# Depthwise-convolution taps moved onto VectorE with a new schedule, and the stick-breaking suffix sums moved to split float32r matmuls

A Trainium2 kernel in raw Bass, reviewed for correctness before it was run.

## The reference

~~~python
import jax, jax.numpy as jnp
from jax import lax
import numpy as np
D_MODEL = 2048
BATCH = 1
SEQ = 256
DEPTH = 1
N_META = 16
D_ATTN = D_MODEL // 2
N_HEADS_SB = 16
HEAD_DIM_SB = D_ATTN // N_HEADS_SB
D_POOL = D_MODEL // 4
POOL_WINDOWS = (2, 4, 8, 16)
N_POOL_GROUPS = len(POOL_WINDOWS)
POOL_GROUP_DIM = D_POOL // N_POOL_GROUPS
D_CONV = D_MODEL // 4
CONV_WIDTH = 31
D_MIX = D_ATTN + D_POOL + D_CONV
D_IN_PROJ = 3 * D_ATTN + D_POOL + 2 * D_CONV
D_FF = ((8 * D_MODEL + 3 * 256 - 1) // (3 * 256)) * 256
BLOCK_Q = 128
EPS = 1e-6
kernel_name = "hybrid_stickbreak_pool_conformer_trunk"
def rmsnorm(x, g):
    xf = x.astype(jnp.float32)
    y = xf * lax.rsqrt(jnp.mean(xf * xf, axis=-1, keepdims=True) + EPS)
    return (y * g.astype(jnp.float32)).astype(x.dtype)
def layernorm(x, g, b):
    xf = x.astype(jnp.float32)
    mu = jnp.mean(xf, axis=-1, keepdims=True)
    var = jnp.mean(jnp.square(xf - mu), axis=-1, keepdims=True)
    y = (xf - mu) * lax.rsqrt(var + EPS)
    return (y * g.astype(jnp.float32) + b.astype(jnp.float32)).astype(x.dtype)
def stick_breaking_attention(q, k, v):
    b, l, h, dh = q.shape
    pad = (-l) % BLOCK_Q
    padw = ((0, 0), (pad, 0), (0, 0), (0, 0))
    qf = jnp.pad(q.astype(jnp.float32) * (dh ** -0.5), padw)
    kf = jnp.pad(k.astype(jnp.float32), padw)
    vf = jnp.pad(v.astype(jnp.float32), padw)
    lp = l + pad
    n_blocks = lp // BLOCK_Q
    key_pos = jnp.arange(lp) - pad
    def one_block(i):
        q_blk = lax.dynamic_slice_in_dim(qf, i * BLOCK_Q, BLOCK_Q, axis=1)
        q_pos = i * BLOCK_Q + jnp.arange(BLOCK_Q) - pad
        z = jnp.einsum('bqhd,bkhd->bhqk', q_blk, kf)
        mask = (key_pos[None, :] < q_pos[:, None]) & (key_pos[None, :] >= 0)
        log_not_beta = jnp.where(mask, -jax.nn.softplus(z), 0.0)
        later = lax.cumsum(log_not_beta, axis=3, reverse=True) - log_not_beta
        weights = jnp.where(mask, jnp.exp(jax.nn.log_sigmoid(z) + later), 0.0)
        return jnp.einsum('bhqk,bkhd->bqhd', weights, vf)
    out = lax.map(one_block, jnp.arange(n_blocks))
    out = jnp.moveaxis(out, 0, 1).reshape(b, lp, h, dh)[:, pad:]
    return out.astype(v.dtype)
def multiscale_pool(u, w_pool, pool_scale):
    b, l, _ = u.shape
    uf = u.astype(jnp.float32)
    cs = jnp.pad(jnp.cumsum(uf, axis=1), ((0, 0), (1, 0), (0, 0)))
    t = jnp.arange(l)
    groups = []
    for g, w in enumerate(POOL_WINDOWS):
        lo, hi = g * POOL_GROUP_DIM, (g + 1) * POOL_GROUP_DIM
        start = jnp.maximum(t + 1 - w, 0)
        csg = cs[:, :, lo:hi]
        window_sum = csg[:, 1:] - csg[:, start]
        count = (t + 1 - start).astype(jnp.float32)[None, :, None]
        groups.append(window_sum / count - uf[:, :, lo:hi])
    pooled = jnp.stack(groups, axis=2)
    mixed = jnp.einsum('blgc,gcd->blgd', pooled, w_pool.astype(jnp.float32))
    mixed = mixed.reshape(b, l, D_POOL) * pool_scale.astype(jnp.float32)
    return mixed.astype(u.dtype)
def conformer_conv(u_glu, w_dw, b_dw, ln_g, ln_b, w_pw):
    a, gate = jnp.split(u_glu, 2, axis=-1)
    u = a * jax.nn.sigmoid(gate)
    y = lax.conv_general_dilated(
        u, w_dw[:, None, :].astype(u.dtype), window_strides=(1,),
        padding=[(CONV_WIDTH - 1, 0)],
        dimension_numbers=('NWC', 'WIO', 'NWC'),
        feature_group_count=D_CONV) + b_dw
    y = layernorm(y, ln_g, ln_b)
    y = jax.nn.silu(y)
    return y @ w_pw
def setup_inputs(seed: int = 0) -> dict:
    key = jax.random.key(seed)
    ks = jax.random.split(key, 20)
    f32 = jnp.float32
    def nrm(k, shape, scale):
        return jax.random.normal(k, shape, f32) * scale
    def gain(k, shape):
        return 1.0 + 0.05 * jax.random.normal(k, shape, f32)
    return {
        "x": nrm(ks[0], (BATCH, SEQ, D_MODEL), 1.0),
        "meta_tokens": nrm(ks[1], (N_META, D_MODEL), 1.0),
        "pre_mix_g": gain(ks[2], (DEPTH, D_MODEL)),
        "w_in": nrm(ks[3], (DEPTH, D_MODEL, D_IN_PROJ), D_MODEL ** -0.5),
        "w_pool": nrm(ks[4], (DEPTH, N_POOL_GROUPS, POOL_GROUP_DIM, POOL_GROUP_DIM), POOL_GROUP_DIM ** -0.5),
        "pool_scale": gain(ks[5], (DEPTH, D_POOL)),
        "w_dw": nrm(ks[6], (DEPTH, CONV_WIDTH, D_CONV), CONV_WIDTH ** -0.5),
        "b_dw": nrm(ks[7], (DEPTH, D_CONV), 0.02),
        "conv_ln_g": gain(ks[8], (DEPTH, D_CONV)),
        "conv_ln_b": nrm(ks[9], (DEPTH, D_CONV), 0.02),
        "w_pw": nrm(ks[10], (DEPTH, D_CONV, D_CONV), D_CONV ** -0.5),
        "mix_out_g": gain(ks[11], (DEPTH, D_MIX)),
        "w_out": nrm(ks[12], (DEPTH, D_MIX, D_MODEL), D_MIX ** -0.5),
        "post_mix_g": gain(ks[13], (DEPTH, D_MODEL)),
        "pre_ffn_g": gain(ks[14], (DEPTH, D_MODEL)),
        "w_gate": nrm(ks[15], (DEPTH, D_MODEL, D_FF), D_MODEL ** -0.5),
        "w_up": nrm(ks[16], (DEPTH, D_MODEL, D_FF), D_MODEL ** -0.5),
        "w_down": nrm(ks[17], (DEPTH, D_FF, D_MODEL), D_FF ** -0.5),
        "post_ffn_g": gain(ks[18], (DEPTH, D_MODEL)),
    }
def reference(x, meta_tokens, pre_mix_g, w_in, w_pool, pool_scale, w_dw, b_dw,
              conv_ln_g, conv_ln_b, w_pw, mix_out_g, w_out, post_mix_g,
              pre_ffn_g, w_gate, w_up, w_down, post_ffn_g):
    b = x.shape[0]
    meta = jnp.broadcast_to(meta_tokens[None].astype(x.dtype), (b, N_META, D_MODEL))
    h = jnp.concatenate([meta, x], axis=1)
    l = h.shape[1]
    splits = [D_ATTN, 2 * D_ATTN, 3 * D_ATTN, 3 * D_ATTN + D_POOL]
    for i in range(DEPTH):
        u = rmsnorm(h, pre_mix_g[i])
        proj = u @ w_in[i]
        q, k, v, u_pool, u_conv = jnp.split(proj, splits, axis=-1)
        heads = (b, l, N_HEADS_SB, HEAD_DIM_SB)
        o_attn = stick_breaking_attention(q.reshape(heads), k.reshape(heads), v.reshape(heads))
        o_attn = o_attn.reshape(b, l, D_ATTN)
        o_pool = multiscale_pool(u_pool, w_pool[i], pool_scale[i])
        o_conv = conformer_conv(u_conv, w_dw[i], b_dw[i], conv_ln_g[i], conv_ln_b[i], w_pw[i])
        g = mix_out_g[i]
        merged = jnp.concatenate([
            rmsnorm(o_attn, g[:D_ATTN]),
            rmsnorm(o_pool, g[D_ATTN:D_ATTN + D_POOL]),
            rmsnorm(o_conv, g[D_ATTN + D_POOL:]),
        ], axis=-1)
        h = h + rmsnorm(merged @ w_out[i], post_mix_g[i])
        u = rmsnorm(h, pre_ffn_g[i])
        ff = (jax.nn.silu(u @ w_gate[i]) * (u @ w_up[i])) @ w_down[i]
        h = h + rmsnorm(ff, post_ffn_g[i])
    return h[:, N_META:]
_drawn_inputs = setup_inputs
def setup_inputs(seed=0):
    import zlib
    import numpy as np
    out = dict(_drawn_inputs(seed))
    spreads = {}
    factors = {'pool_scale': 2.684, 'b_dw': 3.513, 'conv_ln_b': 7.02}
    for name, (base, spread) in spreads.items():
        noise = np.random.default_rng([zlib.crc32(name.encode()), seed]).standard_normal(out[name].shape)
        drawn = base * np.exp(spread * noise) if base else spread * noise
        out[name] = __import__('jax').numpy.asarray(drawn.astype(out[name].dtype))
    for name, factor in factors.items():
        out[name] = (out[name] * factor).astype(out[name].dtype)
    return out
~~~

## The kernel before

This version passed the check below.

Parts that the change does not touch are left out, as marked.

~~~python
from contextlib import ExitStack
import concourse.bass as bass
from concourse import mybir
F32 = mybir.dt.float32
F32R = mybir.dt.float32r
ALU = mybir.AluOpType
ACT = mybir.ActivationFunctionType
AX = mybir.AxisListType
P = 128
EPS = 1e-6
NEG = -1e30
WSLOTS = 4
CK = 4
BLK = 256
DCOLS = 512
LAG = 3
WARM_LOAD, WARM_ROWS, WARM_PARTS, WARM_FFN = 26, 10, 4, 30
POOL_TILES = 2
def build_trunk(nc, x, meta, pre_mix_g, w_in, w_pool, pool_scale, w_dw, b_dw, conv_ln_g, conv_ln_b, w_pw,
                mix_out_g, w_out, post_mix_g, pre_ffn_g, w_gate, w_up, w_down, post_ffn_g, out):
    _, SEQ, D = x.shape
    META = meta.shape[0]
    TOK = META + SEQ
    NQ = SEQ // P
    KT = D // P
    TAPS, DC = w_dw.shape[1], w_dw.shape[2]
    NPG, PG = w_pool.shape[1], w_pool.shape[2]
    DP = NPG * PG
    DA = D - DP - DC
    DH = 64
    FF = w_gate.shape[2]
    FT = FF // P
    CT = DC // P
    PT = DP // P
    KPAD = 3 * P
    GROUPS = DA // BLK
    HPG = BLK // DH
    assert NQ == 2 and P < TOK - P and TOK <= KPAD and PG == P
    Q_CONV = 0
    Q_POOL = Q_CONV + 4 * CK
    Q_ATT = Q_POOL + 2 * CK
    PER_G = 3 * CK
    Q_OUT = Q_ATT + GROUPS * PER_G
    FIRST = 5
    NOB = D // BLK
    Q_FFN = Q_OUT + NOB * CK
    NFB = FF // BLK
    Q_DOWN = Q_FFN + 2 * CK * NFB
    DN = D // DCOLS
    DCH = FT // 2
    SC = (Q_ATT + PER_G)
    C_POOL, C_A, C_GATE = 3 * DA, 3 * DA + DP, 3 * DA + DP + DC
    def attn_at(n):
        g, h = n // HPG, n % HPG
        if g == GROUPS - 1:
            return Q_OUT + 1 + h + h // 2
        return SC + PER_G * g + 1 + 2 * h
    NH = GROUPS * HPG
    HEAD_AT = {attn_at(n): n for n in range(NH)}
    VT_AT = {SC + PER_G * g - 1: g for g in range(GROUPS)}
    Q_TAPS = Q_POOL + CK
    VT = CT - POOL_TILES
    VEC_AT, TURN_AT = 3, 4
    PE_MIX = Q_POOL + 12
    PE_SSP = Q_POOL + 16
    PE_LNM = Q_TAPS + TAPS - 1
    PE_LNV = PE_LNM + 4
    PE_PW = PE_LNV + 9
    PE_SSC = PE_PW + 6
    PE_SSA = Q_OUT + 12
    out_parts = [("side", j) for j in range(FIRST)] + [("attn", j) for j in range(FIRST)] + \
                [("side", j) for j in range(FIRST, NOB - 1)] + [("attn", j) for j in range(FIRST, NOB)] + \
                [("side", NOB - 1)]
    OC = CK // 2
# ... lines 75 to 77 left out
    T_AT = {Q_OUT + OC * n + OC - 1 + 4: j for n, (part, j) in enumerate(out_parts) if part == "attn"}
    Y_AT = {(at if j < NOB - 1 else Q_FFN - 1 + 4): j for at, j in T_AT.items()}
    OUT_PIECES = [(0, slice(0, D // 8)), (0, slice(D // 8, D // 2)), (0, slice(D // 2, D)),
                  (1, slice(0, D // 2)), (1, slice(D // 2, D))]
    with ExitStack() as ctx:
        top = [(nc.sbuf_base + 63) // 64 * 64]
        def place(nbytes):
            at = top[0]
            top[0] += nbytes
            return at
        def sb_at(name, shape, dt, at):
            return nc.alloc_sbuf_tensor_at(name, shape, dt, offset=at)
        CE = CK * BLK
# ... lines 91 to 102 left out
        y = sb_at("y", [P, KT, SEQ], F32, a_y)
        h2rows = sb_at("h2rows", [P, NQ, D], F32, a_y)
        side = sb_at("side", [P, KT * SEQ], F32, a_y)
        a_c = place(4 * 1152)
        cst = sb_at("cst", [P, 1152], F32, a_c)
        a_ff = place(4 * FT * 2 * SEQ)
        ffn = sb_at("ffn", [P, FT, 2, SEQ], F32R, a_ff)
        AR = (FT - KT) * 2 * SEQ
        arena = sb_at("arena", [P, AR], F32, a_ff + 4 * KT * 2 * SEQ)
        assert top[0] <= nc.sbuf_usable_end
        def carve(tensor, at, *dims):
            n = 1
            for d in dims:
                n *= d
            ap = tensor[:, at:at + n]
            if len(dims) == 2:
                ap = ap.rearrange("p (a b) -> p a b", a=dims[0])
            if len(dims) == 3:
                ap = ap.rearrange("p (a b c) -> p a b c", a=dims[0], b=dims[1])
# ... lines 122 to 124 left out
        NV = 4 * KT + PT + 3 * CT
        NB = NV - KT
# ... lines 127 to 136 left out
        V_PRE, V_MIX, V_POST, V_FFN = 0, KT, 2 * KT, 3 * KT
        V_PS, V_BDW = 4 * KT, 4 * KT + PT
        V_LNG, V_LNB = V_BDW + CT, V_BDW + 2 * CT
# ... lines 140 to 145 left out
        GP = TAPS - 1
        SM = TOK - META + (TOK - P) + (TOK - 2 * P)
        S0, S1, S2 = 0, TOK - META, TOK - META + TOK - P
        glu, c = carve(arena, 0, CT, GP + TOK)
        xsm = arena[:, c:c + D]
        cy, c = carve(arena, c, CT, SEQ)
        mf, c = carve(arena, c, CT, SEQ)
        mask, c = carve(arena, c, SM)
        negtri, c = carve(arena, c, P)
        negones, c = carve(arena, c, P)
        rside, c = carve(arena, c, SEQ)
        ra, c = carve(arena, c, SEQ)
        qb, kb, vb, vT = [None] * 2, [None] * 2, [None] * 2, [None] * 2
        grow, e = carve(arena, c, P)
        vrow, e = carve(arena, e, P)
        drow, e = carve(arena, e, P)
        a_s, e = carve(arena, e, 2, TOK)
        sg, e = carve(arena, e, 2, TOK)
        assert e - c <= 2 * SEQ + 4 * KPAD + 3 * BLK
        qb[0], c = carve(arena, c, 2, SEQ)
        kb[0], c = carve(arena, c, 2, KPAD)
        vb[0], c = carve(arena, c, 2, KPAD)
        vT[0], c = carve(arena, c, 3, BLK)
        over = c
        qb[1], c = carve(arena, c, 2, SEQ)
        kb[1], c = carve(arena, c, 2, KPAD)
        vb[1], c = carve(arena, c, 2, KPAD)
        vT[1], c = carve(arena, c, 3, BLK)
        zm, c = carve(arena, c, 2, SM)
        lg, c = carve(arena, c, SM)
        sp, c = carve(arena, c, 2, SM)
        wt, c = carve(arena, c, 4, SM)
        assert c <= AR
        ptmp, c = carve(arena, c, POOL_TILES, SEQ)
        xr, e = carve(arena, over, 3, D)
        assert e <= c
        pu, e = carve(arena, over, PT, TOK)
        pw0, e = carve(arena, e, PT, TOK)
        pw1, e = carve(arena, e, PT, TOK)
        pooled, e = carve(arena, e, PT, SEQ)
        assert e <= c
        tb, e = carve(arena, over, 2, SEQ)
        sqy, e = carve(arena, e, 2, 2, SEQ)
# ... lines 189 to 194 left out
        ps = ctx.enter_context(nc.psum_tensor("ps", [P, 8, 512], F32))
        def sem(name):
            return ctx.enter_context(nc.semaphore(name))
        slot_free = sem("slot_free")
        raw_landed = [sem(f"raw_landed{s}") for s in range(WSLOTS)]
        hi_done, lo_done, chunks_used = sem("hi_done"), sem("lo_done"), sem("chunks_used")
        x_landed = [sem(f"x_landed{m}") for m in range(3)]
        grow_landed, vec_landed, sw_landed, gbc_landed, stored = (
            sem("grow_landed"), sem("vec_landed"), sem("sw_landed"), sem("gbc_landed"), sem("stored"))
        const_step, const_ready, pads_ready, pads0, lg_done = (
            sem("const_step"), sem("const_ready"), sem("pads_ready"), sem("pads0"), sem("lg_done"))
        ss_dve, ss_act, r0_done, xs_dve, xs_act = (
            sem("ss_dve"), sem("ss_act"), sem("r0_done"), sem("xs_dve"), sem("xs_act"))
        grow_turned, grow_done, vec_turned, vec_done, u_made, xt_made, xt_kept, u_hi, u_lo = (
            sem("grow_turned"), sem("grow_done"), sem("vec_turned"), sem("vec_done"), sem("u_made"), sem("xt_made"),
            sem("xt_kept"), sem("u_hi"), sem("u_lo"))
        a_kept, gate_sig, glu_done, tap_done = sem("a_kept"), sem("gate_sig"), sem("glu_done"), sem("tap_done")
        pu_kept, pool_step, mix_made, pm_done, ssp_made, rp_done, pn_done, pool_hi, pool_lo = (
            sem("pu_kept"), sem("pool_step"), sem("mix_made"), sem("pm_done"), sem("ssp_made"), sem("rp_done"),
            sem("pn_done"), sem("pool_hi"), sem("pool_lo"))
        lnm_made, ln_cent, ln_sq, lnv_made, ln_r, ln_y, ln_act, pw_made, oc_done, ssc_made, rc_done, cn_done, \
            conv_hi, conv_lo = (sem(n) for n in ("lnm_made", "ln_cent", "ln_sq", "lnv_made", "ln_r", "ln_y", "ln_act",
                                                 "pw_made", "oc_done", "ssc_made", "rc_done", "cn_done",
                                                 "conv_hi", "conv_lo"))
        v_kept, q_kept, k_kept, vt_made, vt_kept = (
            sem("v_kept"), sem("q_kept"), sem("k_kept"), sem("vt_made"), sem("vt_kept"))
        z_made, zm_done, log_step, sp_done, sum_made, lw_done, wt_done, o_made, o_sq, o_hi, o_acc, o_lo = (
            sem(n) for n in ("z_made", "zm_done", "log_step", "sp_done", "sum_made", "lw_done", "wt_done", "o_made",
                             "o_sq", "o_hi", "o_acc", "o_lo"))
        ssa_made, ra_done, t_done, y_done, y_sq, y_gain, y_acc = (
            sem(n) for n in ("ssa_made", "ra_done", "t_done", "y_done", "y_sq", "y_gain", "y_acc"))
        tiles_added, pool_tap = sem("tiles_added"), sem("pool_tap")
        ssy_made, r1_done, th_done, h2_done, h2_hi, h2_lo, h2_sq, h2_acc, ss2_made, r2_done, rows_made, rows_kept = (
            sem(n) for n in ("ssy_made", "r1_done", "th_done", "h2_done", "h2_hi", "h2_lo", "h2_sq", "h2_acc",
                             "ss2_made", "r2_done", "rows_made", "rows_kept"))
        gs_done, silu_done, us_done, p_done, f_hi, f_lo, low_kept, g_whole, u_whole = (
            sem(n) for n in ("gs_done", "silu_done", "us_done", "p_done", "f_hi", "f_lo", "low_kept", "g_whole",
                             "u_whole"))
        down_free, dsq_done, f_done, sst_done, rd_done, res_done = (
            sem(n) for n in ("down_free", "dsq_done", "f_done", "sst_done", "rd_done", "res_done"))
        def tiles(w):
# ... lines 236 to 240 left out
        def _(sp_eng):
            sp_eng.dma_start(xr[0:META, 2, :], meta).then_inc(x_landed[2], 16)
            for m in range(NQ):
                sp_eng.dma_start(xr[:, m, :], x[0, m * P:(m + 1) * P, :]).then_inc(x_landed[m], 16)
            sp_eng.dma_start(grow[0:KT, :], pre_mix_g.rearrange("a (c p) -> (a c) p", p=P)).then_inc(grow_landed, 16)
            def load(src, kt, n0, q, slot, kts=CK, cols=BLK, wait=True):
                if wait:
                    sp_eng.wait_ge(lo_done, q - WSLOTS + 1)
                    if not isinstance(q, int):
                        sp_eng.sem_inc(slot_free, 1)
                sp_eng.dma_start(raw[:, slot, :].rearrange("p (k n) -> p k n", k=kts),
                                 src[:, kt:kt + kts, bass.ds(n0, cols)]).then_inc(raw_landed[slot], 16)
            for i in range(2):
                for b, col in enumerate((C_A, C_GATE)):
# ... lines 255 to 282 left out
            for n, (m, cols) in enumerate(OUT_PIECES):
                sp_eng.wait_ge(res_done, n + 1)
                sp_eng.dma_start(out_v[:, m, cols], f_acc[:, m, cols]).then_inc(stored, 16)
            sp_eng.wait_ge(stored, 16 * len(OUT_PIECES))
        @block.gpsimd
        def _(pool):
            pool.memset(ident, 0.0).then_inc(const_step, 1)
            pool.memset(ones, 1.0).then_inc(const_step, 1)
            pool.memset(eps, EPS).then_inc(const_step, 1)
            pool.memset(negtri, -1.0).then_inc(const_step, 1)
            pool.memset(negones, -1.0).then_inc(const_step, 1)
            pool.memset(mask, 0.0).then_inc(const_step, 1)
            pool.wait_ge(const_step, 6)
            pool.affine_select(ident, ident, [[-1, P]], ALU.not_equal, 1.0, base=0,
                               channel_multiplier=1).then_inc(const_ready, 1)
            pool.affine_select(negtri, negtri, [[-1, P]], ALU.is_ge, 0.0, base=0,
                               channel_multiplier=1).then_inc(const_ready, 1)
            for at, n, base in ((S0, P - META, META), (S1, P, 0), (S2, TOK - 2 * P, 0)):
                pool.affine_select(mask[:, at:at + n], mask[:, at:at + n], [[1, n]], ALU.is_gt, NEG, base=base,
                                   channel_multiplier=-1).then_inc(const_ready, 1)
            at = 0
            for v in (mix_out_g, post_mix_g, pre_ffn_g, pool_scale, b_dw, conv_ln_g, conv_ln_b):
                n = v.shape[1] // P
                pool.dma_start(vrow[at:at + n, :], v.rearrange("a (c p) -> (a c) p", p=P)).then_inc(vec_landed, 16)
                at += n
            pool.dma_start(drow[0:TAPS * CT, :], w_dw.rearrange("a w (c p) -> (a w c) p", p=P)).then_inc(vec_landed, 16)
            pool.dma_start(wpl, w_pool.rearrange("a g c d -> c (a g) d")).then_inc(sw_landed, 16)
            pool.dma_start(wpw, w_pw.rearrange("a (c p) n -> p (a c) n", p=P)).then_inc(sw_landed, 16)
            pool.memset(glu[:, :, 0:GP], 0.0).then_inc(pads_ready, 1)
            pool.wait_ge(glu_done, 2)
            pool.memset(kb[0][:, :, TOK:KPAD], 0.0).then_inc(pads0, 1)
            pool.memset(vb[0][:, :, TOK:KPAD], 0.0).then_inc(pads0, 1)
            def taps(ws):
                for w in ws:
                    tap = dw[:, w * CT + VT:(w + 1) * CT].rearrange("p (t o) -> p t o", o=1)
                    if w:
                        pool.wait_ge(pool_tap, 2 * w)
                    pool.tensor_tensor(ptmp, glu[:, VT:CT, META + w:META + w + SEQ],
                                       tap.to_broadcast([P, POOL_TILES, SEQ]), ALU.mult).then_inc(pool_tap, 1)
                    bias = vec[:, V_BDW + VT:V_BDW + CT].rearrange("p (t o) -> p t o", o=1)
                    before = cy[:, VT:CT, :] if w else bias.to_broadcast([P, POOL_TILES, SEQ])
                    pool.wait_ge(pool_tap, 2 * w + 1)
                    pool.tensor_tensor(cy[:, VT:CT, :], ptmp, before, ALU.add).then_inc(pool_tap, 1)
            pool.wait_ge(vec_done, 2)
            pool.wait_ge(pads_ready, 1)
            taps(range(0, TAPS // 2))
            pool.wait_ge(pm_done, NPG + 1)
            pool.tensor_tensor(sq4[:, 0:2, :], sq4[:, 0:2, :], sq4[:, 2:4, :], ALU.add).then_inc(tiles_added, 1)
            pool.wait_ge(tiles_added, 1)
            pool.tensor_tensor(sq4[:, 0, :], sq4[:, 0, :], sq4[:, 1, :], ALU.add).then_inc(tiles_added, 1)
            pool.wait_ge(pn_done, PT)
            pool.memset(kb[1][:, :, TOK:KPAD], 0.0).then_inc(pads_ready, 1)
            pool.memset(vb[1][:, :, TOK:KPAD], 0.0).then_inc(pads_ready, 1)
            taps(range(TAPS // 2, TAPS))
            def add_tiles(src, n):
                pool.tensor_tensor(sq4[:, 0:2, :], src[:, 0:2, :], src[:, 2:4, :], ALU.add).then_inc(tiles_added, 1)
                pool.wait_ge(tiles_added, 2 * n - 1)
                pool.tensor_tensor(sq4[:, 0, :], sq4[:, 0, :], sq4[:, 1, :], ALU.add).then_inc(tiles_added, 1)
            pool.wait_ge(ssp_made, 1)
            pool.wait_ge(tap_done, TAPS * VT)
            pool.wait_ge(pool_tap, 2 * TAPS)
            add_tiles(cy, 2)
            pool.wait_ge(ln_sq, 1)
            add_tiles(sq4, 3)
            pool.wait_ge(oc_done, 2)
            add_tiles(sq4, 4)
            acc2 = accy.rearrange("p a t -> p (a t)")
            for j in range(1, NOB):
                pool.wait_ge(h2_sq, j + 1)
                if j >= 2:
                    pool.wait_ge(h2_acc, j - 1)
                pool.tensor_tensor(acc2, sqh[:, 0, :] if j == 1 else acc2, sqh[:, j, :], ALU.add).then_inc(h2_acc, 1)
        def hi_view(ap):
            return ap.bitcast(F32)
        @block.scalar
        def _(act):
            def split_hi(q, slot, turn):
                act.wait_ge(raw_landed[slot], 16 * (turn + 1))
                if not isinstance(q, int) or q >= WSLOTS:
                    act.wait_ge(chunks_used, q - WSLOTS + 1)
                act.activation(w_hi[:, slot, :], raw[:, slot, :], ACT.Copy).then_inc(hi_done, 1)
            def split(q):
                split_hi(q, q % WSLOTS, q // WSLOTS)
            step = [0]
            def inv_rms(dst, src, n, done):
                act.activation(dst, src, ACT.Ln, bias=eps[0:dst.shape[0]], scale=1.0 / n).then_inc(log_step, 1)
                step[0] += 1
                act.wait_ge(log_step, step[0])
# ... lines 371 to 373 left out
            act.wait_ge(x_landed[2], 16)
            act.activation(xsm[0:META], xr[0:META, 2, :], ACT.Square, accum_out=ss0[0:META, 2:3]).then_inc(ss_act, 1)
            act.wait_ge(ss_act, 1)
            inv_rms(r0[0:META, 2:3], ss0[0:META, 2:3], D, r0_done)
            act.wait_ge(r0_done, 1)
            act.activation(xsm[0:META], xr[0:META, 2, :], ACT.Copy, scale=r0[0:META, 2:3]).then_inc(xs_act, 1)
            act.wait_ge(x_landed[1], 16)
            act.activation(xs[:, 1, 0:D // 2], xr[:, 1, 0:D // 2], ACT.Square, accum_out=ss0[:, 1:2]).then_inc(ss_act, 1)
            act.wait_ge(ss_dve, 3)
            inv_rms(r0[:, 0:2], ss0[:, 0:2], D, r0_done)
            act.wait_ge(r0_done, 2)
            act.activation(xs[:, 1, 0:D // 2], xr[:, 1, 0:D // 2], ACT.Copy, scale=r0[:, 1:2]).then_inc(xs_act, 1)
            act.wait_ge(grow_turned, 1)
            act.copy(vec[:, 0:KT], ps[:, 0, 0:KT]).then_inc(grow_done, 1)
            act.wait_ge(grow_done, 1)
            for kt in range(KT):
                act.wait_ge(u_made, kt + 1)
                act.activation(u[:, kt, 0, :], ps[:, 4 + kt % 4, 0:TOK], ACT.Copy,
                               scale=vec[:, V_PRE + kt:V_PRE + kt + 1]).then_inc(u_hi, 1)
                if kt % CK == CK - 1:
                    split(kt // CK)
            def soft(n):
                act.wait_ge(zm_done, n + 1)
                if n >= 1:
                    act.wait_ge(sp_done, n)
                act.activation(lg, zm[:, n % 2], ACT.Abs).then_inc(log_step, 1)
                step[0] += 1
                act.wait_ge(log_step, step[0])
                act.activation(lg, lg, ACT.Exp, scale=-1.0).then_inc(log_step, 1)
                step[0] += 1
                act.wait_ge(log_step, step[0])
                act.activation(lg, lg, ACT.Ln, bias=1.0).then_inc(lg_done, 1)
            def weights(n):
                act.wait_ge(lw_done, n + 1)
                act.activation(wt[:, n % 4], wt[:, n % 4], ACT.Exp).then_inc(wt_done, 1)
            def head_pair_out(n):
                kt = n // 2
                o = ps[:, 7, (kt % 2) * SEQ:(kt % 2 + 1) * SEQ]
                act.wait_ge(o_made, kt + 1)
                if kt >= 1:
                    act.wait_ge(o_acc, kt)
                act.activation(sq_o, o, ACT.Square).then_inc(o_sq, 1)
                act.activation(ffn[:, kt, 0, :], o, ACT.Copy, scale=vec[:, V_MIX + kt:V_MIX + kt + 1]).then_inc(o_hi, 1)
            def y_squares(j):
                act.wait_ge(y_done, j + 1)
# ... lines 419 to 421 left out
            def y_gains(j):
                act.wait_ge(y_sq, j + 1)
                for kt in (2 * j, 2 * j + 1):
                    act.activation(y[:, kt, :], y[:, kt, :], ACT.Copy,
                                   scale=vec[:, V_POST + kt:V_POST + kt + 1]).then_inc(y_gain, 1)
            for q in range(WSLOTS, Q_FFN + CK):
                if q < Q_FFN + CK - 1:
                    split(q)
                e = q - 4
                if q == VEC_AT + LAG:
                    act.wait_ge(vec_turned, 1)
                    act.copy(vec[:, KT:NV], ps[:, 7, 0:NB]).then_inc(vec_done, 1)
                    act.copy(dw, ps[:, 7, P:P + TAPS * CT]).then_inc(vec_done, 1)
                if 0 <= q - LAG - TURN_AT < NOB:
                    j = q - LAG - TURN_AT
                    act.wait_ge(xt_made, j + 1)
                    if j == 0:
                        act.wait_ge(u_made, KT)
                    act.copy(xT[:, 2 * j:2 * j + 2, :],
                             ps[:, 4 + j % 4, :].rearrange("p (a t) -> p a t", a=2)).then_inc(xt_kept, 1)
# ... lines 442 to 457 left out
                if Q_ATT <= e < Q_OUT:
                    g, b = (e - Q_ATT) // PER_G, (e - Q_ATT) % PER_G
                    if b % CK == CK - 1:
                        act.wait_ge(chunks_used, e + 1)
                        if b < CK:
                            if g == 1:
                                act.wait_ge(pads_ready, 3)
                            if g >= 2:
                                act.wait_ge(vt_made, g - 1)
# ... lines 467 to 481 left out
                    for m in range(2):
                        act.copy(vT[g % 2][:, :, m * P:(m + 1) * P],
                                 ps[:, 5 + m, 0:KPAD].rearrange("p (k d) -> p k d", k=3)).then_inc(vt_kept, 1)
                if q - 5 in HEAD_AT:
                    weights(HEAD_AT[q - 5])
                if q - 3 in HEAD_AT:
                    soft(HEAD_AT[q - 3])
                if q - 7 in HEAD_AT and HEAD_AT[q - 7] % 2:
                    head_pair_out(HEAD_AT[q - 7])
                if q == PE_MIX + LAG:
                    act.wait_ge(mix_made, 1)
                    for g in range(NPG):
                        act.activation(mf[:, g, :], ps[:, 5 + g // 2, (g % 2) * SEQ:(g % 2 + 1) * SEQ], ACT.Copy,
                                       scale=vec[:, V_PS + g:V_PS + g + 1]).then_inc(pm_done, 1)
                    act.wait_ge(pm_done, NPG)
                    act.activation(sq4, mf, ACT.Square).then_inc(pm_done, 1)
                if q == PE_SSP + LAG:
                    act.wait_ge(ssp_made, 1)
                    inv_rms(rside, ps[:, 7, 0:SEQ], DP, rp_done)
# ... lines 501 to 503 left out
                if q == PE_LNM + LAG + 1:
                    act.wait_ge(ln_cent, CT)
                    act.activation(sq4, cy, ACT.Square).then_inc(ln_sq, 1)
                if q == PE_LNV + LAG:
                    act.wait_ge(lnv_made, 1)
                    act.wait_ge(pn_done, PT)
                    inv_rms(rside, ps[:, 0, 0:SEQ], DC, ln_r)
                if q == PE_LNV + LAG + 2:
                    act.wait_ge(ln_y, CT)
                    act.wait_ge(pool_lo, 1)
                    for t in range(CT):
                        act.activation(mf[:, t, :], cy[:, t, :], ACT.Silu,
                                       bias=vec[:, V_LNB + t:V_LNB + t + 1]).then_inc(ln_act, 1)
                    act.preload_act_table_set("natural_log_exp_and_others")
                if q == PE_PW + LAG + 1:
                    act.wait_ge(pw_made, 2)
                    act.copy(cy, ps[:, 0:2, :].rearrange("p b (c t) -> p (b c) t", c=2)).then_inc(oc_done, 1)
                    act.activation(sq4, ps[:, 0:2, :].rearrange("p b (c t) -> p (b c) t", c=2),
                                   ACT.Square).then_inc(oc_done, 1)
# ... lines 523 to 618 left out
        def _(dve):
            def split_lo(q, slot):
                dve.wait_ge(hi_done, q + 1)
                dve.tensor_tensor(w_lo[:, slot, :], raw[:, slot, :], hi_view(w_hi[:, slot, :]),
                                  ALU.subtract).then_inc(lo_done, 1)
            def split(q):
                split_lo(q, q % WSLOTS)
# ... lines 626 to 632 left out
            dve.wait_ge(ss_act, 2)
            dve.tensor_tensor(ss0[:, 1:2], ss0[:, 1:2], sst[:, 0:1], ALU.add).then_inc(ss_dve, 1)
            dve.wait_ge(r0_done, 2)
            for m, n in ((0, 0), (0, 1), (1, 1)):
                half = slice(n * D // 2, (n + 1) * D // 2)
                dve.tensor_scalar(xs[:, m, half], xr[:, m, half], r0[:, m:m + 1], None, ALU.mult).then_inc(xs_dve, 1)
            for kt in range(KT):
                dve.wait_ge(u_hi, kt + 1)
                dve.scalar_tensor_tensor(u[:, kt, 1, :], ps[:, 4 + kt % 4, 0:TOK], vec[:, V_PRE + kt:V_PRE + kt + 1],
                                         hi_view(u[:, kt, 0, :]), ALU.mult, ALU.subtract).then_inc(u_lo, 1)
                if kt % CK == CK - 1:
                    split(kt // CK)
            def masked(n):
                dve.wait_ge(z_made, n + 1)
                dve.tensor_tensor(zm[:, n % 2], ps[:, 5 + n % 2, 0:SM], mask, ALU.add).then_inc(zm_done, 1)
            def softplus(n):
                dve.wait_ge(lg_done, n + 1)
                dve.scalar_tensor_tensor(sp[:, n % 2], zm[:, n % 2], 0.0, lg, ALU.max, ALU.add).then_inc(sp_done, 1)
            def log_weights(n):
                dve.wait_ge(sum_made, n + 1)
                if n >= 4:
                    dve.wait_ge(o_made, n // 2 - 1)
                dve.scalar_tensor_tensor(wt[:, n % 4], ps[:, 5 + n % 2, 0:SM], 0.0, mask,
                                         ALU.min, ALU.add).then_inc(lw_done, 1)
            def head_pair_out(n):
                kt = n // 2
                dve.wait_ge(o_hi, kt + 1)
                dve.scalar_tensor_tensor(ffn[:, kt, 1, :], ps[:, 7, (kt % 2) * SEQ:(kt % 2 + 1) * SEQ],
                                         vec[:, V_MIX + kt:V_MIX + kt + 1], hi_view(ffn[:, kt, 0, :]),
                                         ALU.mult, ALU.subtract).then_inc(o_lo, 1)
                dve.wait_ge(o_sq, kt + 1)
                if kt == 0:
                    dve.tensor_copy(acc_o, sq_o).then_inc(o_acc, 1)
                else:
                    dve.wait_ge(o_acc, kt)
                    dve.tensor_tensor(acc_o, acc_o, sq_o, ALU.add).then_inc(o_acc, 1)
            def both(r):
                return r.rearrange("p (a t) -> p a t", a=1).to_broadcast([P, 2, SEQ])
            def add_squares(j):
# ... lines 672 to 674 left out
                else:
                    dve.wait_ge(y_acc, j)
                    dve.tensor_tensor(accy, accy, sqy[:, j % 2], ALU.add).then_inc(y_acc, 1)
            def input_lo(j):
                for kt in (2 * j, 2 * j + 1):
                    dve.wait_ge(h2_hi, kt + 1)
                    dve.scalar_tensor_tensor(u[:, kt, 1, 0:SEQ], xT[:, kt, :], vec[:, V_FFN + kt:V_FFN + kt + 1],
                                             hi_view(u[:, kt, 0, 0:SEQ]), ALU.mult, ALU.subtract).then_inc(h2_lo, 1)
            for q in range(WSLOTS, Q_FFN + CK):
                if q < Q_FFN + CK - 1:
# ... lines 685 to 687 left out
                if q - 3 in HEAD_AT:
                    masked(HEAD_AT[q - 3])
                if q - 7 in HEAD_AT and HEAD_AT[q - 7] % 2:
                    head_pair_out(HEAD_AT[q - 7])
                for i in range(2):
                    if q - 4 == Q_CONV + 2 * i * CK + 2 * CK - 1:
                        dve.wait_ge(a_kept, i + 1)
                        dve.wait_ge(gate_sig, i + 1)
                        dve.tensor_tensor(glu[:, 2 * i:2 * i + 2, GP:GP + TOK], a_s, sg, ALU.mult).then_inc(glu_done, 1)
                w = q - Q_TAPS
                if 0 <= w < TAPS:
                    if w == 0:
                        dve.wait_ge(vec_done, 2)
                        dve.wait_ge(pads_ready, 1)
                        dve.wait_ge(glu_done, 2)
                    for t in range(VT):
                        src = glu[:, t, META + w:META + w + SEQ]
                        tap = dw[:, w * CT + t:w * CT + t + 1]
                        if w == 0:
                            dve.tensor_scalar(cy[:, t, :], src, tap, vec[:, V_BDW + t:V_BDW + t + 1],
                                              ALU.mult, ALU.add).then_inc(tap_done, 1)
                        else:
                            dve.wait_ge(tap_done, (w - 1) * VT + t + 1)
                            dve.scalar_tensor_tensor(cy[:, t, :], src, tap, cy[:, t, :],
                                                     ALU.mult, ALU.add).then_inc(tap_done, 1)
                if q - 3 in HEAD_AT:
                    softplus(HEAD_AT[q - 3])
                if q == Q_POOL + 2 * CK + LAG + 1:
                    dve.wait_ge(pu_kept, 2)
                    src = pu
                    for n in range(NPG):
                        d = 1 << n
                        lo = 2 * d - 1
                        dst = (pw0, pw1)[n % 2]
                        dve.tensor_tensor(dst[:, n:NPG, lo:TOK], src[:, n:NPG, lo:TOK], src[:, n:NPG, lo - d:TOK - d],
                                          ALU.add).then_inc(pool_step, 1)
                        dve.wait_ge(pool_step, 2 * n + 1)
                        dve.scalar_tensor_tensor(pooled[:, n, :], dst[:, n, META:TOK], 1.0 / (2 * d), pu[:, n, META:TOK],
                                                 ALU.mult, ALU.subtract).then_inc(pool_step, 1)
                        src = dst
                if q == PE_SSP + LAG:
                    dve.wait_ge(rp_done, 1)
                    for t in range(PT):
                        g = V_MIX + DA // P + t
                        dve.scalar_tensor_tensor(mf[:, t, :], mf[:, t, :], vec[:, g:g + 1], rside,
                                                 ALU.mult, ALU.mult).then_inc(pn_done, 1)
                if q == PE_SSP + LAG + 1:
                    dve.wait_ge(pool_hi, 1)
                    at = DA // P
                    dve.tensor_tensor(ffn[:, at:at + PT, 1, :], mf, hi_view(ffn[:, at:at + PT, 0, :]),
                                      ALU.subtract).then_inc(pool_lo, 1)
                if q == PE_LNM + LAG:
                    dve.wait_ge(lnm_made, 1)
                    for t in range(CT):
                        dve.scalar_tensor_tensor(cy[:, t, :], ps[:, 0, 0:SEQ], -1.0 / DC, cy[:, t, :],
                                                 ALU.mult, ALU.add).then_inc(ln_cent, 1)
                if q == PE_LNV + LAG + 1:
                    dve.wait_ge(ln_r, 1)
                    for t in range(CT):
                        dve.scalar_tensor_tensor(cy[:, t, :], cy[:, t, :], vec[:, V_LNG + t:V_LNG + t + 1], rside,
                                                 ALU.mult, ALU.mult).then_inc(ln_y, 1)
                if q == PE_SSC + LAG:
                    dve.wait_ge(rc_done, 1)
# ... lines 751 to 861 left out
        def _(pe):
# ... lines 863 to 962 left out
            def scores(n):
# ... lines 964 to 968 left out
                    pe.wait_ge(pads0, 2)
                if n >= 2:
                    pe.wait_ge(lw_done, n - 1)
                pe.wait_ge(vt_kept, 2 * (g + 1))
                for k, (at, t0) in enumerate(tiles_of):
                    mm = pe.matmul(z[:, at:at + TOK - t0], kb[g % 2][half, t, k * P:(k + 1) * P],
                                   qb[g % 2][half, t, t0 - META:SEQ], start=k == 0, stop=k == 2, skip_group_check=True)
                mm.then_inc(z_made, 1)
            def later_sums(n):
                z, s = ps[:, 5 + n % 2, :], sp[:, n % 2]
                pe.wait_ge(sp_done, n + 1)
                if n == 0:
                    pe.wait_ge(const_ready, 2)
                pe.matmul(z[:, 0:SM], negtri, s[:, 0:SM], start=False, stop=False, skip_group_check=True)
                pe.matmul(z[:, P - META:SEQ], negones, s[:, S1:S2], start=False, stop=False, skip_group_check=True)
                n2 = SM - S2
                step = S2 - SEQ
                ends = z[:, SEQ - step:SEQ + step].rearrange("p (a t) -> p a t", a=2)[:, :, step - n2:step]
                pe.matmul(ends, negones, s[:, S2:SM].rearrange("p (a t) -> p a t", a=1).to_broadcast([P, 2, n2]),
                          start=False, stop=True, skip_group_check=True).then_inc(sum_made, 1)
            def values(kt):
                g, t = 2 * kt // HPG, 2 * kt % HPG // 2
                pe.wait_ge(wt_done, 2 * kt + 2)
                if kt:
                    pe.wait_ge(o_lo, kt)
                for k, (at, t0) in enumerate(tiles_of):
                    for e in range(2):
                        mm = pe.matmul(ps[e * DH:(e + 1) * DH, 7, t * SEQ + t0 - META:(t + 1) * SEQ],
                                       vT[g % 2][:, k, t * P + e * DH:t * P + (e + 1) * DH],
                                       wt[:, (2 * kt + e) % 4, at:at + TOK - t0], start=k == 0, stop=k == 2,
                                       skip_group_check=True)
                mm.then_inc(o_made, 1)
            def side_work(q):
                if q - 4 in HEAD_AT and HEAD_AT[q - 4] % 2:
# ... lines 1003 to 1007 left out
                if q in VT_AT:
# ... lines 1009 to 1015 left out
                    for m in range(2):
                        for k in range(3):
                            mm = pe.transpose(ps[:, 5 + m, k * P:(k + 1) * P], vb[g % 2][:, m, k * P:(k + 1) * P], ident)
                    mm.then_inc(vt_made, 1)
                if q == PE_MIX:
                    pe.wait_ge(sw_landed, 32)
# ... lines 1022 to 1155 left out
_INS = ['x', 'meta_tokens', 'pre_mix_g', 'w_in', 'w_pool', 'pool_scale', 'w_dw', 'b_dw', 'conv_ln_g', 'conv_ln_b',
        'w_pw', 'mix_out_g', 'w_out', 'post_mix_g', 'pre_ffn_g', 'w_gate', 'w_up', 'w_down', 'post_ffn_g']
def kernel(**inputs):
# ... lines 1159 to 1163 left out
    for name in _INS:
        a = np.ascontiguousarray(inputs[name])
        arrays[f"in_{name}"] = a
        args.append(nc.dram_tensor(f"in_{name}", a.shape, mybir.dt.from_np(a.dtype), kind="ExternalInput").ap())
    out = nc.dram_tensor("out", inputs["x"].shape, F32, kind="ExternalOutput").ap()
# ... lines 1169 to 1172 left out
~~~

## The change

The change takes the convolution taps off GpSimd. It issues all 124 of them from VectorE, starting as soon as the first half of the gated input exists, a few per weight chunk, and it frees `ptmp` and `pool_tap`. The suffix sums over softplus values no longer use plain fp32 matmuls. ScalarE writes a rounded high part, VectorE writes the remainder, and both go through float32r matmuls against rounded copies of the sign matrices. The two parts reuse the storage of `zm` and `sp`, so only the two small sign matrices take new arena space.

~~~diff
--- before.py
+++ after.py
@@ -14,9 +14,8 @@
 BLK = 256
 DCOLS = 512
 LAG = 3
 WARM_LOAD, WARM_ROWS, WARM_PARTS, WARM_FFN = 26, 10, 4, 30
-POOL_TILES = 2
 def build_trunk(nc, x, meta, pre_mix_g, w_in, w_pool, pool_scale, w_dw, b_dw, conv_ln_g, conv_ln_b, w_pw,
                 mix_out_g, w_out, post_mix_g, pre_ffn_g, w_gate, w_up, w_down, post_ffn_g, out):
     _, SEQ, D = x.shape
     META = meta.shape[0]
@@ -58,9 +57,17 @@
     NH = GROUPS * HPG
     HEAD_AT = {attn_at(n): n for n in range(NH)}
     VT_AT = {SC + PER_G * g - 1: g for g in range(GROUPS)}
     Q_TAPS = Q_POOL + CK
-    VT = CT - POOL_TILES
+    TAP_FROM, TAP_BUSY = 3 * CK, SC + 1
+    POOL_AT = Q_POOL + 2 * CK + LAG + 1
+    TAP_ORDER = [(w, t) for pair in range(CT // 2) for w in range(TAPS) for t in (2 * pair, 2 * pair + 1)]
+    TAPS_AT, n_taps = {}, 0
+    for q in range(TAP_FROM, SC + PER_G + 2):
+        many = 0 if q in (POOL_AT, POOL_AT + 1) else 4 if q < TAP_BUSY else 3
+        TAPS_AT[q] = range(n_taps, min(n_taps + many, len(TAP_ORDER)))
+        n_taps = TAPS_AT[q].stop
+    assert n_taps == len(TAP_ORDER)
     VEC_AT, TURN_AT = 3, 4
     PE_MIX = Q_POOL + 12
     PE_SSP = Q_POOL + 16
     PE_LNM = Q_TAPS + TAPS - 1
@@ -108,8 +115,9 @@
         a_ff = place(4 * FT * 2 * SEQ)
         ffn = sb_at("ffn", [P, FT, 2, SEQ], F32R, a_ff)
         AR = (FT - KT) * 2 * SEQ
         arena = sb_at("arena", [P, AR], F32, a_ff + 4 * KT * 2 * SEQ)
+        arena_r = sb_at("arena_r", [P, AR], F32R, a_ff + 4 * KT * 2 * SEQ)
         assert top[0] <= nc.sbuf_usable_end
         def carve(tensor, at, *dims):
             n = 1
             for d in dims:
@@ -152,8 +160,10 @@
         mf, c = carve(arena, c, CT, SEQ)
         mask, c = carve(arena, c, SM)
         negtri, c = carve(arena, c, P)
         negones, c = carve(arena, c, P)
+        negtri_r, _ = carve(arena_r, c, P)
+        negones_r, c = carve(arena_r, c + P, P)
         rside, c = carve(arena, c, SEQ)
         ra, c = carve(arena, c, SEQ)
         qb, kb, vb, vT = [None] * 2, [None] * 2, [None] * 2, [None] * 2
         grow, e = carve(arena, c, P)
@@ -170,14 +180,15 @@
         qb[1], c = carve(arena, c, 2, SEQ)
         kb[1], c = carve(arena, c, 2, KPAD)
         vb[1], c = carve(arena, c, 2, KPAD)
         vT[1], c = carve(arena, c, 3, BLK)
+        sp_hi, _ = carve(arena_r, c, 2, SM)
         zm, c = carve(arena, c, 2, SM)
         lg, c = carve(arena, c, SM)
+        sp_lo, _ = carve(arena_r, c, 2, SM)
         sp, c = carve(arena, c, 2, SM)
         wt, c = carve(arena, c, 4, SM)
         assert c <= AR
-        ptmp, c = carve(arena, c, POOL_TILES, SEQ)
         xr, e = carve(arena, over, 3, D)
         assert e <= c
         pu, e = carve(arena, over, PT, TOK)
         pw0, e = carve(arena, e, PT, TOK)
@@ -202,8 +213,9 @@
         grow_landed, vec_landed, sw_landed, gbc_landed, stored = (
             sem("grow_landed"), sem("vec_landed"), sem("sw_landed"), sem("gbc_landed"), sem("stored"))
         const_step, const_ready, pads_ready, pads0, lg_done = (
             sem("const_step"), sem("const_ready"), sem("pads_ready"), sem("pads0"), sem("lg_done"))
+        signs_rounded, sp_hi_done, sp_lo_done = sem("signs_rounded"), sem("sp_hi_done"), sem("sp_lo_done")
         ss_dve, ss_act, r0_done, xs_dve, xs_act = (
             sem("ss_dve"), sem("ss_act"), sem("r0_done"), sem("xs_dve"), sem("xs_act"))
         grow_turned, grow_done, vec_turned, vec_done, u_made, xt_made, xt_kept, u_hi, u_lo = (
             sem("grow_turned"), sem("grow_done"), sem("vec_turned"), sem("vec_done"), sem("u_made"), sem("xt_made"),
@@ -222,9 +234,9 @@
             sem(n) for n in ("z_made", "zm_done", "log_step", "sp_done", "sum_made", "lw_done", "wt_done", "o_made",
                              "o_sq", "o_hi", "o_acc", "o_lo"))
         ssa_made, ra_done, t_done, y_done, y_sq, y_gain, y_acc = (
             sem(n) for n in ("ssa_made", "ra_done", "t_done", "y_done", "y_sq", "y_gain", "y_acc"))
-        tiles_added, pool_tap = sem("tiles_added"), sem("pool_tap")
+        tiles_added = sem("tiles_added")
         ssy_made, r1_done, th_done, h2_done, h2_hi, h2_lo, h2_sq, h2_acc, ss2_made, r2_done, rows_made, rows_kept = (
             sem(n) for n in ("ssy_made", "r1_done", "th_done", "h2_done", "h2_hi", "h2_lo", "h2_sq", "h2_acc",
                              "ss2_made", "r2_done", "rows_made", "rows_kept"))
         gs_done, silu_done, us_done, p_done, f_hi, f_lo, low_kept, g_whole, u_whole = (
@@ -308,40 +320,27 @@
             pool.dma_start(drow[0:TAPS * CT, :], w_dw.rearrange("a w (c p) -> (a w c) p", p=P)).then_inc(vec_landed, 16)
             pool.dma_start(wpl, w_pool.rearrange("a g c d -> c (a g) d")).then_inc(sw_landed, 16)
             pool.dma_start(wpw, w_pw.rearrange("a (c p) n -> p (a c) n", p=P)).then_inc(sw_landed, 16)
             pool.memset(glu[:, :, 0:GP], 0.0).then_inc(pads_ready, 1)
+            pool.wait_ge(const_ready, 2)
+            pool.tensor_copy(negtri_r, negtri).then_inc(signs_rounded, 1)
+            pool.tensor_copy(negones_r, negones).then_inc(signs_rounded, 1)
             pool.wait_ge(glu_done, 2)
             pool.memset(kb[0][:, :, TOK:KPAD], 0.0).then_inc(pads0, 1)
             pool.memset(vb[0][:, :, TOK:KPAD], 0.0).then_inc(pads0, 1)
-            def taps(ws):
-                for w in ws:
-                    tap = dw[:, w * CT + VT:(w + 1) * CT].rearrange("p (t o) -> p t o", o=1)
-                    if w:
-                        pool.wait_ge(pool_tap, 2 * w)
-                    pool.tensor_tensor(ptmp, glu[:, VT:CT, META + w:META + w + SEQ],
-                                       tap.to_broadcast([P, POOL_TILES, SEQ]), ALU.mult).then_inc(pool_tap, 1)
-                    bias = vec[:, V_BDW + VT:V_BDW + CT].rearrange("p (t o) -> p t o", o=1)
-                    before = cy[:, VT:CT, :] if w else bias.to_broadcast([P, POOL_TILES, SEQ])
-                    pool.wait_ge(pool_tap, 2 * w + 1)
-                    pool.tensor_tensor(cy[:, VT:CT, :], ptmp, before, ALU.add).then_inc(pool_tap, 1)
-            pool.wait_ge(vec_done, 2)
-            pool.wait_ge(pads_ready, 1)
-            taps(range(0, TAPS // 2))
             pool.wait_ge(pm_done, NPG + 1)
             pool.tensor_tensor(sq4[:, 0:2, :], sq4[:, 0:2, :], sq4[:, 2:4, :], ALU.add).then_inc(tiles_added, 1)
             pool.wait_ge(tiles_added, 1)
             pool.tensor_tensor(sq4[:, 0, :], sq4[:, 0, :], sq4[:, 1, :], ALU.add).then_inc(tiles_added, 1)
             pool.wait_ge(pn_done, PT)
             pool.memset(kb[1][:, :, TOK:KPAD], 0.0).then_inc(pads_ready, 1)
             pool.memset(vb[1][:, :, TOK:KPAD], 0.0).then_inc(pads_ready, 1)
-            taps(range(TAPS // 2, TAPS))
             def add_tiles(src, n):
                 pool.tensor_tensor(sq4[:, 0:2, :], src[:, 0:2, :], src[:, 2:4, :], ALU.add).then_inc(tiles_added, 1)
                 pool.wait_ge(tiles_added, 2 * n - 1)
                 pool.tensor_tensor(sq4[:, 0, :], sq4[:, 0, :], sq4[:, 1, :], ALU.add).then_inc(tiles_added, 1)
             pool.wait_ge(ssp_made, 1)
-            pool.wait_ge(tap_done, TAPS * VT)
-            pool.wait_ge(pool_tap, 2 * TAPS)
+            pool.wait_ge(tap_done, TAPS * CT)
             add_tiles(cy, 2)
             pool.wait_ge(ln_sq, 1)
             add_tiles(sq4, 3)
             pool.wait_ge(oc_done, 2)
@@ -402,8 +401,11 @@
                 act.activation(lg, lg, ACT.Exp, scale=-1.0).then_inc(log_step, 1)
                 step[0] += 1
                 act.wait_ge(log_step, step[0])
                 act.activation(lg, lg, ACT.Ln, bias=1.0).then_inc(lg_done, 1)
+            def softplus_hi(n):
+                act.wait_ge(sp_done, n + 1)
+                act.activation(sp_hi[:, n % 2], sp[:, n % 2], ACT.Copy).then_inc(sp_hi_done, 1)
             def weights(n):
                 act.wait_ge(lw_done, n + 1)
                 act.activation(wt[:, n % 4], wt[:, n % 4], ACT.Exp).then_inc(wt_done, 1)
             def head_pair_out(n):
@@ -487,8 +489,10 @@
                 if q - 3 in HEAD_AT:
                     soft(HEAD_AT[q - 3])
                 if q - 7 in HEAD_AT and HEAD_AT[q - 7] % 2:
                     head_pair_out(HEAD_AT[q - 7])
+                if q - 3 in HEAD_AT:
+                    softplus_hi(HEAD_AT[q - 3])
                 if q == PE_MIX + LAG:
                     act.wait_ge(mix_made, 1)
                     for g in range(NPG):
                         act.activation(mf[:, g, :], ps[:, 5 + g // 2, (g % 2) * SEQ:(g % 2 + 1) * SEQ], ACT.Copy,
@@ -647,8 +651,12 @@
                 dve.tensor_tensor(zm[:, n % 2], ps[:, 5 + n % 2, 0:SM], mask, ALU.add).then_inc(zm_done, 1)
             def softplus(n):
                 dve.wait_ge(lg_done, n + 1)
                 dve.scalar_tensor_tensor(sp[:, n % 2], zm[:, n % 2], 0.0, lg, ALU.max, ALU.add).then_inc(sp_done, 1)
+            def softplus_lo(n):
+                dve.wait_ge(sp_hi_done, n + 1)
+                dve.tensor_tensor(sp_lo[:, n % 2], sp[:, n % 2], hi_view(sp_hi[:, n % 2]),
+                                  ALU.subtract).then_inc(sp_lo_done, 1)
             def log_weights(n):
                 dve.wait_ge(sum_made, n + 1)
                 if n >= 4:
                     dve.wait_ge(o_made, n // 2 - 1)
@@ -693,27 +701,29 @@
                     if q - 4 == Q_CONV + 2 * i * CK + 2 * CK - 1:
                         dve.wait_ge(a_kept, i + 1)
                         dve.wait_ge(gate_sig, i + 1)
                         dve.tensor_tensor(glu[:, 2 * i:2 * i + 2, GP:GP + TOK], a_s, sg, ALU.mult).then_inc(glu_done, 1)
-                w = q - Q_TAPS
-                if 0 <= w < TAPS:
-                    if w == 0:
+                for n in TAPS_AT.get(q, ()):
+                    w, t = TAP_ORDER[n]
+                    if n == 0:
                         dve.wait_ge(vec_done, 2)
                         dve.wait_ge(pads_ready, 1)
+                        dve.wait_ge(glu_done, 1)
+                    if n == 2 * TAPS:
                         dve.wait_ge(glu_done, 2)
-                    for t in range(VT):
-                        src = glu[:, t, META + w:META + w + SEQ]
-                        tap = dw[:, w * CT + t:w * CT + t + 1]
-                        if w == 0:
-                            dve.tensor_scalar(cy[:, t, :], src, tap, vec[:, V_BDW + t:V_BDW + t + 1],
-                                              ALU.mult, ALU.add).then_inc(tap_done, 1)
-                        else:
-                            dve.wait_ge(tap_done, (w - 1) * VT + t + 1)
-                            dve.scalar_tensor_tensor(cy[:, t, :], src, tap, cy[:, t, :],
-                                                     ALU.mult, ALU.add).then_inc(tap_done, 1)
+                    src = glu[:, t, META + w:META + w + SEQ]
+                    tap = dw[:, w * CT + t:w * CT + t + 1]
+                    if w == 0:
+                        dve.tensor_scalar(cy[:, t, :], src, tap, vec[:, V_BDW + t:V_BDW + t + 1],
+                                          ALU.mult, ALU.add).then_inc(tap_done, 1)
+                    else:
+                        dve.wait_ge(tap_done, n - 1)
+                        dve.scalar_tensor_tensor(cy[:, t, :], src, tap, cy[:, t, :],
+                                                 ALU.mult, ALU.add).then_inc(tap_done, 1)
                 if q - 3 in HEAD_AT:
                     softplus(HEAD_AT[q - 3])
-                if q == Q_POOL + 2 * CK + LAG + 1:
+                    softplus_lo(HEAD_AT[q - 3])
+                if q == POOL_AT:
                     dve.wait_ge(pu_kept, 2)
                     src = pu
                     for n in range(NPG):
                         d = 1 << n
@@ -974,19 +984,22 @@
                     mm = pe.matmul(z[:, at:at + TOK - t0], kb[g % 2][half, t, k * P:(k + 1) * P],
                                    qb[g % 2][half, t, t0 - META:SEQ], start=k == 0, stop=k == 2, skip_group_check=True)
                 mm.then_inc(z_made, 1)
             def later_sums(n):
-                z, s = ps[:, 5 + n % 2, :], sp[:, n % 2]
-                pe.wait_ge(sp_done, n + 1)
+                z = ps[:, 5 + n % 2, :]
+                pe.wait_ge(sp_lo_done, n + 1)
                 if n == 0:
-                    pe.wait_ge(const_ready, 2)
-                pe.matmul(z[:, 0:SM], negtri, s[:, 0:SM], start=False, stop=False, skip_group_check=True)
-                pe.matmul(z[:, P - META:SEQ], negones, s[:, S1:S2], start=False, stop=False, skip_group_check=True)
+                    pe.wait_ge(signs_rounded, 2)
                 n2 = SM - S2
                 step = S2 - SEQ
                 ends = z[:, SEQ - step:SEQ + step].rearrange("p (a t) -> p a t", a=2)[:, :, step - n2:step]
-                pe.matmul(ends, negones, s[:, S2:SM].rearrange("p (a t) -> p a t", a=1).to_broadcast([P, 2, n2]),
-                          start=False, stop=True, skip_group_check=True).then_inc(sum_made, 1)
+                for s in (sp_hi[:, n % 2], sp_lo[:, n % 2]):
+                    pe.matmul(z[:, 0:SM], negtri_r, s[:, 0:SM], start=False, stop=False, skip_group_check=True)
+                for k, s in enumerate((sp_hi[:, n % 2], sp_lo[:, n % 2])):
+                    pe.matmul(z[:, P - META:SEQ], negones_r, s[:, S1:S2], start=False, stop=False, skip_group_check=True)
+                    mm = pe.matmul(ends, negones_r, s[:, S2:SM].rearrange("p (a t) -> p a t", a=1).to_broadcast([P, 2, n2]),
+                                   start=False, stop=k == 1, skip_group_check=True)
+                mm.then_inc(sum_made, 1)
             def values(kt):
                 g, t = 2 * kt // HPG, 2 * kt % HPG // 2
                 pe.wait_ge(wt_done, 2 * kt + 2)
                 if kt:
~~~

## The check

The check is the build for the chip, then a run in the instruction-level simulator with its race detector on. The run must end, and the outputs must be finite and agree with the reference within bounds. The ways it can end:

A. it passes
B. a data race: two accesses to the same memory (SBUF, PSUM or DRAM) that nothing orders, a PSUM bank conflict among them
C. a semaphore race: a wait that different increments can meet, or an increment or clear that is not ordered with a wait and can change what the wait sees
D. deadlock or hang: instructions wait on each other for ever, whether the build finds the cycle, the simulator stops, or the run times out
E. NaN or inf turns up in an output or on the way
F. wrong values: finite, but they differ from the reference by more than the check allows
G. a read of memory that was never written or still holds another tile's data, or an access out of bounds
H. the build refuses the kernel: no space, an operand or instruction that the hardware rules do not allow, or a check of the builder such as low-precision accumulation
I. the chip stops the program with an error

## The review, before the run

Constants: SEQ 256, META 16, TOK 272, SM 416, CT 4, TAPS 31, Q_POOL 16, SC 36, Q_OUT 72. Heads sit at 37, 39, 41, 43, 49, … 67, 73, 74, 76, 77.

**Overlay of `sp_hi` on `zm`.** ScalarE overwrites `zm[n%2]` in `softplus_hi`, after `act.wait_ge(sp_done, n + 1)`. By then VectorE's last read of `zm` is complete, and ScalarE's own Abs read was waited out through `log_step`. The next writer is `masked(n+2)`. It needs `z_made` n+3, and `scores(n+2)` waits `lw_done` n+1. `log_weights(n)` in turn waits `sum_made` n+1, so the PE reads of `sp_hi` are finished.

**Overlay of `sp_lo` on `sp`.** The subtract is elementwise at identical addresses and starts after `sp_hi_done`, so ScalarE has finished reading `sp`. `softplus(n+2)` reaches this slot only through `lg_done`, `zm_done` and `z_made`, which is the same chain.

**Deadlock from the new ScalarE/VectorE round trip.** In one iteration ScalarE runs `soft`, `head_pair_out`, `softplus_hi`. VectorE runs `masked`, `head_pair_out`, taps, `softplus`, `softplus_lo`. VectorE's `head_pair_out` needs `o_hi`, which ScalarE issues before `softplus_hi`, so there is no cycle. ScalarE's `head_pair_out` in iteration s+3 needs `values` from PE step s, while PE waits on `sp_lo_done` at a later step. The tight last group also closes: at iterations 76, 77, 79 and 80 no odd head is due for output.

**Tap schedule.** Chunks 12..27 carry 4 taps each (64), 28 and 29 carry none, and 30..36 carry 28 more, giving 92. From 37 on there are 3 per chunk, so tap 123 falls at chunk 47 and the assertion holds. `PE_LNM` is 50. `wait_ge(tap_done, n - 1)` means taps 0..n-2 are done, and n-2 is the previous tap of the same channel tile. Taps 62 and 63 have w = 0 and need no predecessor.

**Tap inputs.** The first half of `glu` is issued at iteration 11, before tap 0 at 12. The second half is issued at 19, before tap 62 at 27. Both have `glu_done` waits, and `vec_done` and `pads_ready` are waited first.

**Earlier writes to `cy`.** `cy` and `mf` share storage with `xsm`. VectorE has passed `u_hi` for all 16 tiles, hence `u_made`, so the PE reads of `xsm` are over.

**GpSimd.** `add_tiles(cy, 2)` waits for `TAPS * CT` = 124 increments, which matches. The `tiles_added` arithmetic is unchanged. The `kb[1]` and `vb[1]` memsets come sooner but still follow `pn_done`, after the last use of the pooling scratch.

**Sign matrices.** GpSimd copies after `const_ready` 2, and `negones` is covered by `const_step` 6. PE waits `signs_rounded` 2. The values 0 and -1 are exact in any rounding.

**Space.** The sign copies shift later buffers by 256 columns. `over` becomes 7512 and the end 14072, under AR = 14336. `xr` needs 6144 of the 6560 columns from `over`. `tb`, `sqy` and plausible sizes for the rest of the late scratch in the omitted lines fit, but that cannot be read here.

**PSUM.** `later_sums` still accumulates without start onto a bank whose 416 columns `scores` wrote. All six matmuls use the same three column sets, and the increment is on the last. The PSUM page's `has_written` rule in the Trainium skill is respected. Reordering the additions is harmless.

**Numerics.** High plus rounded remainder against ±1 keeps nearly full fp32 accuracy. Masked entries give softplus 0 in both parts.

**Least trusted place.** It is the build rules. One doubt is float32r output from `pool.tensor_copy(negtri_r, negtri)`. Another is the float32r moving operand broadcast to [P, 2, 16]. A leftover use of `VT` in unseen lines would also stop the build. ScalarE and VectorE appear to write float32r already, and all the counts are even, so these look acceptable.

A 0.83, B 0.04, C 0.01, D 0.03, E 0.01, F 0.02, G 0.01, H 0.04, I 0.01

Forecast: A.

## The result

The version passed the check. It also gave the right result on a Trainium2 chip.

## An earlier try

An earlier version of this change deadlocked:

~~~text
DeadlockException: Deadlock detected!
simulate(): machine quiescent with 62 timeline(s) still parked — deadlock:
  core 0 I-1201: parked on SemWait { wait: SyncWait { sync_type: semaphore, id: 173, ant_name: Some("sp_done"), wait_mode: sem_ge_imm, wait_value: Some(4), wait_reg: None }, receive_overhead_ns: 8 }
  core 0 I-1203: parked on DeviceAcquire { device: Engine { engine: Activation, component: WAIT_STAGE }, role: OTHER, parts: DeviceParts { mask: 65535, mode: 0 } }
  core 0 I-1204: parked on DeviceAcquire { device: Engine { engine: Activation, component: WAIT_STAGE }, role: OTHER, parts: DeviceParts { mask: 65535, mode: 0 } }
  core 0 I-1206: parked on DeviceAcquire { device: Engine { engine: Activation, component: WAIT_STAGE }, role: OTHER, parts: DeviceParts { mask: 65535, mode: 0 } }
  core 0 I-186: parked on SemWait { wait: SyncWait { sync_type: semaphore, id: 106, ant_name: Some("lo_done"), wait_mode: sem_ge_reg, wait_value: None, wait_reg: Some("SP_tmp_183") }, receive_overhead_ns: 0 }
[cut]
~~~

From that version to this one:

~~~diff
--- before.py
+++ after.py
@@ -396,18 +396,19 @@
                 if n >= 1:
                     act.wait_ge(sp_done, n)
                 act.activation(lg, zm[:, n % 2], ACT.Abs).then_inc(log_step, 1)
                 step[0] += 1
                 act.wait_ge(log_step, step[0])
                 act.activation(lg, lg, ACT.Exp, scale=-1.0).then_inc(log_step, 1)
                 step[0] += 1
                 act.wait_ge(log_step, step[0])
                 act.activation(lg, lg, ACT.Ln, bias=1.0).then_inc(lg_done, 1)
+            def softplus_hi(n):
                 act.wait_ge(sp_done, n + 1)
                 act.activation(sp_hi[:, n % 2], sp[:, n % 2], ACT.Copy).then_inc(sp_hi_done, 1)
             def weights(n):
                 act.wait_ge(lw_done, n + 1)
                 act.activation(wt[:, n % 4], wt[:, n % 4], ACT.Exp).then_inc(wt_done, 1)
             def head_pair_out(n):
                 kt = n // 2
                 o = ps[:, 7, (kt % 2) * SEQ:(kt % 2 + 1) * SEQ]
                 act.wait_ge(o_made, kt + 1)
@@ -483,18 +484,20 @@
                     for m in range(2):
                         act.copy(vT[g % 2][:, :, m * P:(m + 1) * P],
                                  ps[:, 5 + m, 0:KPAD].rearrange("p (k d) -> p k d", k=3)).then_inc(vt_kept, 1)
                 if q - 5 in HEAD_AT:
                     weights(HEAD_AT[q - 5])
                 if q - 3 in HEAD_AT:
                     soft(HEAD_AT[q - 3])
                 if q - 7 in HEAD_AT and HEAD_AT[q - 7] % 2:
                     head_pair_out(HEAD_AT[q - 7])
+                if q - 3 in HEAD_AT:
+                    softplus_hi(HEAD_AT[q - 3])
                 if q == PE_MIX + LAG:
                     act.wait_ge(mix_made, 1)
                     for g in range(NPG):
                         act.activation(mf[:, g, :], ps[:, 5 + g // 2, (g % 2) * SEQ:(g % 2 + 1) * SEQ], ACT.Copy,
                                        scale=vec[:, V_PS + g:V_PS + g + 1]).then_inc(pm_done, 1)
                     act.wait_ge(pm_done, NPG)
                     act.activation(sq4, mf, ACT.Square).then_inc(pm_done, 1)
                 if q == PE_SSP + LAG:
                     act.wait_ge(ssp_made, 1)
~~~

## Why

The earlier try settles the riskiest place. There, the wait on `sp_done` and the Copy into `sp_hi` stood at the end of `soft(n)`.

Heads 0 to 3 sit at 37, 39, 41 and 43. Both engines act on a head at q = head + 3, and they finish an odd head's pair at q = head + 7. At q = 46 these coincide: head 3 starts (46 - 3 = 43) and head 1's pair is finished (46 - 7 = 39).

In the earlier try, ScalarE's order at q = 46 was `soft(3)`, including `act.wait_ge(sp_done, n + 1)` with value 4, and only then `head_pair_out(1)`. VectorE's order is `masked(3)`, `head_pair_out(1)`, the taps, then `softplus(3)`.

- The fourth `sp_done` comes from `softplus(3)`, which stands behind VectorE's `dve.wait_ge(o_hi, kt + 1)` with value 1.
- The first `o_hi` comes from ScalarE's `head_pair_out(1)`, which stood behind the wait for 4.

Each engine waited for something behind the other's wait. The message names `sp_done` with wait value 4. The iterations for heads 0 to 2 (40, 42, 44) finish no odd head, so they could pass. The SP engine's park on `lo_done` fits a stopped VectorE, but it is not counted out here.

The new version puts `softplus_hi` after ScalarE's `head_pair_out`. `o_hi` is then incremented before ScalarE waits for the fourth `sp_done`. VectorE passes its wait, reaches `softplus(3)`, and only then waits for the fourth `sp_hi_done`. The same coincidence returns for heads 7 and 11. In the last group the starts fall at 76, 77, 79 and 80 and the odd finishes at 81 and 84, so none coincide.

**Shared storage.** `sp_hi` lies on `zm`, and its writer waits for `sp_done` n+1, after VectorE's last read of `zm`. `sp_lo` lies on `sp`. VectorE's `softplus_lo` waits for `sp_hi_done`, which follows ScalarE's read of `sp` and also orders VectorE's own write of `sp` before its read. Slot reuse by head n+2 runs through `sum_made`, `lw_done` and `z_made`. Dropping the `sp_hi_done` wait would let VectorE read `sp_hi` before it is written (not run).

**PE.** For the two parts, `later_sums` waits on `pe.wait_ge(sp_lo_done, n + 1)`; head 0 also waits for `signs_rounded`. This covers `sp_hi` too, because VectorE waited for `sp_hi_done` before that increment. `mm.then_inc(sum_made, 1)` sits on the last of six matmuls. Placing it inside the loop would count twice per head (not run).

**Taps.** `TAP_ORDER` holds 2 × 31 × 2 = 124 entries, two channel tiles interleaved. `dve.wait_ge(tap_done, n - 1)` therefore covers tap n-2, the previous one of the same tile. Waiting for n - 2 would leave that dependence unordered (not run). GpSimd waits for `TAPS * CT` = 124.

**Space and values.** `wt` ends at column 14072 of 14336. 0 and -1 survive rounding, and high part plus remainder kept the suffix sums accurate enough for the check.

The evidence does not show the margin of the value check, what the split costs or saves in time, or the layout in the lines left out. The pass says only that these were good enough.

## On a chip

The result states that this version also gave the right result on a Trainium2 chip, so nothing is left open for that run; how many times it ran is not shown. Same-engine read-after-write needs care on a chip, since the Trainium skill's VectorE page measures stale reads with no semaphore between two consecutive instructions; the code puts the `sp_hi_done` wait between `softplus` and `softplus_lo`.

## The review in hindsight

The forecast was right, and the deciding step was the comparison of both engines' orders: "VectorE's `head_pair_out` needs `o_hi`, which ScalarE issues before `softplus_hi`, so there is no cycle." The earlier try differs from the passing version in exactly that order, and it deadlocked. The review also checked the last group's head positions, where the spacing changes.

There is one small omission, though the argument given holds for any iteration. The review lists iterations 76, 77, 79 and 80 as free of odd heads due for output, yet does not name the iterations where start and finish do coincide: 46, 58 and 70. Those are the trips on which the order matters.

The least trust went to float32r operands and a leftover `VT`. The build accepted the operands and met no leftover `VT`, and the earlier try shows that the engine order was the more fragile place.

## What to carry to other kernels

When a change adds a round trip between two engines inside one loop iteration, write out both engines' instruction orders for that iteration and check that no wait stands ahead of an increment that the other engine must receive before it can satisfy that wait. Do it on the trips where work for different items coincides, here the start of head 3 and the finish of head 1's pair, because earlier trips can pass and hide the cycle. A wait placed at the end of a helper takes effect before everything its caller issues afterwards, so splitting the helper can be the whole repair.
